# A change to a kernel

A Trainium2 kernel in Tile for eight cores. Each change is traced through the code before it is run; then its result is given, and at the end why.

## The reference

~~~python
import math
import jax, jax.numpy as jnp
from jax import lax
import numpy as np
D_MODEL = 1024
BATCH = 1
SEQ = 512
DEPTH = 1
HEAD_DIM = 64
SWA_HEADS = 8
SWA_KV_HEADS = 2
SWA_GROUP = SWA_HEADS // SWA_KV_HEADS
WINDOW = 128
DIFF_HEADS = 4
DIFF_VDIM = 2 * HEAD_DIM
BLOCK = 128
D_FF = 2816
CONV_WIDTH = 3
RMS_EPS = 1e-6
NEG_INF = -1e30
SWA_Q = SWA_HEADS * HEAD_DIM
SWA_KV = SWA_KV_HEADS * HEAD_DIM
DIFF_QK = DIFF_HEADS * 2 * HEAD_DIM
DIFF_V = DIFF_HEADS * DIFF_VDIM
IN_COLS = SWA_Q + 2 * SWA_KV + 2 * DIFF_QK + DIFF_V + 2 * D_MODEL
kernel_name = "hybrid_swa_sink_diffattn_alibi_convffn_adaln"
def _rmsnorm(x, g):
    xf = x.astype(jnp.float32)
    y = xf * lax.rsqrt(jnp.mean(xf * xf, axis=-1, keepdims=True) + RMS_EPS)
    return (y * g.astype(jnp.float32)).astype(x.dtype)
def _alibi_slopes(n):
    return jnp.array([2.0 ** (-8.0 * (i + 1) / n) for i in range(n)], dtype=jnp.float32)
def _sliding_window_attention(q, k, v, sinks, slopes):
    b, s, _, d = q.shape
    nb = s // BLOCK
    qb = q.reshape(b, nb, BLOCK, SWA_KV_HEADS, SWA_GROUP, d)
    def with_prev(t):
        tb = t.reshape(b, nb, BLOCK, SWA_KV_HEADS, d)
        prev = jnp.concatenate([jnp.zeros_like(tb[:, :1]), tb[:, :-1]], axis=1)
        return jnp.concatenate([prev, tb], axis=2)
    kb, vb = with_prev(k), with_prev(v)
    scores = jnp.einsum('bnqkgd,bnskd->bnkgqs', qb, kb).astype(jnp.float32) * (d ** -0.5)
    qi = jnp.arange(BLOCK)[:, None]
    kj = jnp.arange(2 * BLOCK)[None, :]
    delta = qi + BLOCK - kj
    key_pos = jnp.arange(nb)[:, None, None] * BLOCK - BLOCK + kj[None]
    valid = (delta >= 0) & (delta < WINDOW) & (key_pos >= 0)
    bias = -slopes[:, :, None, None] * delta.astype(jnp.float32)
    scores = jnp.where(valid[None, :, None, None], scores + bias, NEG_INF)
    sink = jnp.broadcast_to(sinks.astype(jnp.float32).reshape(SWA_KV_HEADS, SWA_GROUP, 1, 1),
                            scores.shape[:-1] + (1,))
    probs = jax.nn.softmax(jnp.concatenate([scores, sink], axis=-1), axis=-1)[..., :-1]
    out = jnp.einsum('bnkgqs,bnskd->bnqkgd', probs.astype(v.dtype), vb)
    return out.reshape(b, s, SWA_HEADS * d)
def _diff_attention(q, k, v, lam, lam_init, subln_g, slopes):
    b, s = q.shape[:2]
    nb = s // BLOCK
    qb = jnp.moveaxis(q.reshape(b, nb, BLOCK, DIFF_HEADS, 2, HEAD_DIM), 1, 0)
    key_pos = jnp.arange(s)
    scale = HEAD_DIM ** -0.5
    def block_fn(args):
        qblk, n = args
        scores = jnp.einsum('bqhmd,bshmd->bhmqs', qblk, k).astype(jnp.float32) * scale
        q_pos = n * BLOCK + jnp.arange(BLOCK)
        delta = q_pos[:, None] - key_pos[None, :]
        scores = scores - slopes[:, None, None, None] * delta.astype(jnp.float32)
        scores = jnp.where(delta >= 0, scores, NEG_INF)
        p = jax.nn.softmax(scores, axis=-1)
        a = p[:, :, 0] - lam * p[:, :, 1]
        return jnp.einsum('bhqs,bshe->bqhe', a.astype(v.dtype), v)
    out = lax.map(block_fn, (qb, jnp.arange(nb)))
    out = jnp.moveaxis(out, 0, 1).reshape(b, s, DIFF_HEADS, DIFF_VDIM)
    out = _rmsnorm(out, subln_g) * (1.0 - lam_init)
    return out.reshape(b, s, DIFF_V)
def _conv_ffn(h, w_up, conv_w, conv_b, w_down):
    u = h @ w_up
    a, g = jnp.split(u, 2, axis=-1)
    s = a.shape[1]
    ap = jnp.pad(a, ((0, 0), (CONV_WIDTH - 1, 0), (0, 0)))
    a = ap[:, 0:s] * conv_w[0] + ap[:, 1:s + 1] * conv_w[1] + ap[:, 2:s + 2] * conv_w[2] + conv_b
    return (jax.nn.gelu(a, approximate=False) * g) @ w_down
def setup_float32(seed: int = 0) -> dict:
    key = jax.random.key(0)
    ks = jax.random.split(key, 20)
    nrm = lambda k, shape, s: jax.random.normal(k, shape, jnp.float32) * s
    D = D_MODEL
    return {
        "x": nrm(ks[0], (BATCH, SEQ, D), 1.0),
        "c": nrm(ks[1], (BATCH, D), 1.0),
        "w_ada": nrm(ks[2], (DEPTH, D, 6 * D), 0.5 * D ** -0.5),
        "b_ada": nrm(ks[3], (DEPTH, 6 * D), 0.02),
        "norm1_g": 1.0 + nrm(ks[4], (DEPTH, D), 0.02),
        "w_in": nrm(ks[5], (DEPTH, D, IN_COLS), D ** -0.5),
        "swa_sinks": nrm(ks[6], (DEPTH, SWA_HEADS), 1.0),
        "diff_lambda": nrm(ks[7], (DEPTH, 4, HEAD_DIM), 0.1),
        "diff_subln_g": 1.0 + nrm(ks[8], (DEPTH, DIFF_VDIM), 0.02),
        "w_branch_swa": nrm(ks[9], (DEPTH, SWA_Q, D), SWA_Q ** -0.5),
        "w_branch_diff": nrm(ks[10], (DEPTH, DIFF_V, D), DIFF_V ** -0.5),
        "w_out": nrm(ks[11], (DEPTH, D, D), D ** -0.5),
        "norm2_g": 1.0 + nrm(ks[12], (DEPTH, D), 0.02),
        "w_up": nrm(ks[13], (DEPTH, D, 2 * D_FF), D ** -0.5),
        "conv_w": nrm(ks[14], (DEPTH, CONV_WIDTH, D_FF), CONV_WIDTH ** -0.5),
        "conv_b": nrm(ks[15], (DEPTH, D_FF), 0.02),
        "w_down": nrm(ks[16], (DEPTH, D_FF, D), D_FF ** -0.5),
        "final_g": 1.0 + nrm(ks[17], (D,), 0.02),
    }
def reference_float32(x, c, w_ada, b_ada, norm1_g, w_in, swa_sinks, diff_lambda, diff_subln_g,
              w_branch_swa, w_branch_diff, w_out, norm2_g, w_up, conv_w, conv_b, w_down, final_g):
    b, s, _ = x.shape
    sizes = [SWA_Q, SWA_KV, SWA_KV, DIFF_QK, DIFF_QK, DIFF_V, D_MODEL, D_MODEL]
    points = [int(p) for p in np.cumsum(sizes)[:-1]]
    slopes_swa = _alibi_slopes(SWA_HEADS).reshape(SWA_KV_HEADS, SWA_GROUP)
    slopes_diff = _alibi_slopes(DIFF_HEADS)
    cs = jax.nn.silu(c)
    for l in range(DEPTH):
        mod = cs @ w_ada[l] + b_ada[l]
        shift1, scale1, gate1, shift2, scale2, gate2 = [m[:, None, :] for m in jnp.split(mod, 6, axis=-1)]
        h = _rmsnorm(x, norm1_g[l]) * (1.0 + scale1) + shift1
        proj = h @ w_in[l]
        qa, ka, va, qd, kd, vd, ga, gd = jnp.split(proj, points, axis=-1)
        out_a = _sliding_window_attention(
            qa.reshape(b, s, SWA_HEADS, HEAD_DIM),
            ka.reshape(b, s, SWA_KV_HEADS, HEAD_DIM),
            va.reshape(b, s, SWA_KV_HEADS, HEAD_DIM),
            swa_sinks[l], slopes_swa)
        lam_init = 0.8 - 0.6 * math.exp(-0.3 * l)
        lp = diff_lambda[l].astype(jnp.float32)
        lam = jnp.exp(jnp.sum(lp[0] * lp[1])) - jnp.exp(jnp.sum(lp[2] * lp[3])) + lam_init
        out_d = _diff_attention(
            qd.reshape(b, s, DIFF_HEADS, 2, HEAD_DIM),
            kd.reshape(b, s, DIFF_HEADS, 2, HEAD_DIM),
            vd.reshape(b, s, DIFF_HEADS, DIFF_VDIM),
            lam, lam_init, diff_subln_g[l], slopes_diff)
        merged = (jax.nn.sigmoid(ga) * (out_a @ w_branch_swa[l])
                  + jax.nn.sigmoid(gd) * (out_d @ w_branch_diff[l]))
        x = x + gate1 * (merged @ w_out[l])
        h2 = _rmsnorm(x, norm2_g[l]) * (1.0 + scale2) + shift2
        x = x + gate2 * _conv_ffn(h2, w_up[l], conv_w[l], conv_b[l], w_down[l])
    return _rmsnorm(x, final_g)
_drawn_inputs = setup_float32
def setup_float32(seed=0):
    import zlib
    import numpy as np
    out = dict(_drawn_inputs(seed))
    spreads = {}
    factors = {'norm1_g': 8.0,
     'swa_sinks': 100.505,
     'diff_lambda': 3.973,
     'diff_subln_g': 27.309,
     'norm2_g': 8.0,
     'conv_b': 22.233,
     'final_g': 24.826}
    for name, (base, spread) in spreads.items():
        noise = np.random.default_rng([zlib.crc32(name.encode()), seed]).standard_normal(out[name].shape)
        drawn = base * np.exp(spread * noise) if base else spread * noise
        out[name] = __import__('jax').numpy.asarray(drawn.astype(out[name].dtype))
    for name, factor in factors.items():
        out[name] = (out[name] * factor).astype(out[name].dtype)
    return out
def setup_inputs():
    return {k: jnp.asarray(v).astype(jnp.bfloat16) for k, v in setup_float32(0).items()}
def reference(**inputs):
    out = reference_float32(**{k: v.astype(jnp.float32) for k, v in inputs.items()})
    return jax.tree.map(lambda v: v.astype(jnp.bfloat16), out)
~~~

## The kernel

This version passes the check below. Parts that the changes do not touch are left out, as marked.

~~~python
import ml_dtypes
import numpy as np
from concourse import mybir, bass
import concourse.tile as tile
BF = mybir.dt.bfloat16
F16 = mybir.dt.float16
F32 = mybir.dt.float32
ALU = mybir.AluOpType
ACTF = mybir.ActivationFunctionType
GROUPS = [list(range(8))]
EPS = 1e-6
ALL8 = ("core_a", "core_b", "hbm")
def input_shard_spec():
    return {
        "c": (None, ALL8),
        "w_ada": (None, ALL8, None),
        "norm2_g": (None, ALL8),
        "final_g": (ALL8,),
        "swa_sinks": (None, ("core_b", "hbm")),
        "w_branch_swa": (None, None, ALL8),
        "w_branch_diff": (None, None, ALL8),
        "w_out": (None, None, ALL8),
        "w_down": (None, None, ALL8),
    }
# ... lines 25 to 37 left out
def kernel(tc, ins, outs):
# ... lines 39 to 61 left out
    ):
        T = lambda shape, dt, name: sb.tile(shape, dt, name=name)
# ... lines 64 to 70 left out
        g_modc = T([128, 8, 8], F32, "g_modc")
# ... lines 72 to 76 left out
        xs = [T([128, 1024], BF, f"x{b}") for b in range(4)]
        wada1 = T([128, 2048], BF, "wada1")
        wada2 = T([128, 4096], BF, "wada2")
# ... lines 80 to 91 left out
        wdn = T([128, 8, 3, 128], BF, "wdn")
# ... lines 93 to 95 left out
        fgb = T([128, 128], BF, "fgb")
        idf = T([128, 128], F32, "idf")
        order, queued = [], []
        def after(inst, dep, cls):
            tc.add_manual_dep(
                inst.ins, dep.ins.name, mybir.DependencyInfo(cls, mybir.DependencyReason.DATA), reason="dma pacing")
        def D(o, i, small=False, depth=3):
            inst = nc.sync.dma_start(o, i)
            if order:
                after(inst, order[-1], mybir.DependencyClass.NoSync)
            order.append(inst)
            if not small:
                if len(queued) >= depth:
                    after(inst, queued[-depth], mybir.DependencyClass.Sync)
                queued.append(inst)
            return inst
        DA = nc.scalar.dma_start
        nc.vector.memset(rows[:], 0.0)
        nc.vector.memset(wdn[:, 7, :, :], 0.0)
        ncol = T([128, 4], F32, "ncol")
# ... lines 116 to 125 left out
        def load_rest():
# ... lines 127 to 140 left out
            for g in range(2):
                D(wg[:, :, g, :], w_in_v[:, :, bass.ds(pid * 128 + 2304 + 1024 * g, 128)])
            D(wada2[:, 0:3072], w_ada[:, 2048:5120])
            D(wba[:], ins["w_branch_swa"][0].rearrange("(k p) c -> p k c", p=128))
            D(wbd[:], ins["w_branch_diff"][0].rearrange("(k p) c -> p k c", p=128))
            D(wo[:], ins["w_out"][0].rearrange("(k p) c -> p k c", p=128))
            uoff = nc.s_assert_within(nc.sync.snap(pid * 384 - (pid >> 2) * ((pid >> 1) & 1) * (pid & 1) * 256), 0, 2432)
            D(rowsb[0:3, :], ins["conv_w"][0][:, bass.ds(uoff, 384)], True)
            D(rowsb[3:4, :], ins["conv_b"][:, bass.ds(uoff, 384)], True)
            wupv = w_up.rearrange("p k (g c) -> p k g c", g=2)
            for g in range(2):
                for k in (0, 4):
                    D(wup[:, k:k + 4, g, :], wupv[:, k:k + 4, g, bass.ds(uoff, 384)], depth=2)
            D(wada2[:, 3072:4096], w_ada[:, 5120:6144], depth=2)
            wd = ins["w_down"][0]
            wdv = wd[0:2688, :].rearrange("(r p t) c -> p r (t c)", r=7, t=3)
            for r, n in ((0, 4), (4, 3)):
                D(wdn[:, r:r + n, :, :].rearrange("p r t c -> p r (t c)"), wdv[:, r:r + n, :], depth=1)
            D(wdn[86:128, 7, :, :].rearrange("p t c -> p (t c)"), wd[2690:2816, :].rearrange("(p t) c -> p (t c)", t=3))
            D(wdn[85:86, 7, 1:3, :].rearrange("p t c -> p (t c)"), wd[2688:2690, :].rearrange("(p t) c -> p (t c)", t=2))
            D(fgb[:], ins["final_g"][:].partition_broadcast(128))
        load_rest()
        idh = T([128, 128], F16, "idh")
        idb = T([128, 128], BF, "idb")
        nc.vector.tensor_copy(idh[:], idf[:])
        nc.vector.tensor_copy(idb[:], idf[:])
        ones = T([128, 128], F16, "ones")
        nc.vector.memset(ones[:], 1.0)
        acth = T([128, 3, 514], F16, "acth")
        def rsqrt_into(dst, ssq, n, w):
            t = wk.tile([128, w], F32, name="rsq_t", bufs=4)
            nc.vector.tensor_scalar(t[:], ssq, 1.0 / n, EPS, op0=ALU.mult, op1=ALU.add)
            nc.gpsimd.tensor_tensor(dst, t[:], ncol[:, 0:w], op=ALU.pow)
        with tc.collective(replica_groups=GROUPS, shared_outs=[t[:] for t in shared], sems=len(shared)) as cc:
            sems = list(cc.sems)
            def send(dst, src):
                s = sems.pop(0)
                inc = cc.remote_dma_broadcast_einops(dst[:], src, remote_sem=s, repeat="R p f -> S p R f")
                cc.wait_inc(s, inc, acquire=[dst[:]])
            def split(pay, ssq):
                nc.vector.tensor_copy(pay[:, 256:258], ssq)
                nc.vector.tensor_tensor(pay[:, 258:260], ssq, pay[:, 256:258], op=ALU.subtract)
            def total(dst, g):
                nc.vector.tensor_reduce(
                    dst[:], g[:, :, 256:260].rearrange("p r (l b) -> p b r l", l=2), axis=mybir.AxisListType.XY, op=ALU.add)
            first = len(nc.cur_bb.bb.instructions)
            one1 = T([1, 1], BF, "one1")
            nc.vector.memset(one1[:], 1.0)
            ps_c0 = ptr.tile([128, 1], F32, name="tr")
            nc.tensor.matmul(ps_c0[:], crow[:], one1[:], start=True, stop=True)
            th = T([128, 1], F32, "th")
            nc.scalar.activation(th[:], ps_c0[:], ACTF.Tanh, scale=0.5)
            cs = T([128, 1], F32, "cs")
            nc.vector.scalar_tensor_tensor(cs[:], th[:], 1.0, ps_c0[:], op0=ALU.add, op1=ALU.mult)
            cs2 = T([128, 2], BF, "cs2")
            nc.vector.tensor_scalar(cs2[:, 0:1], cs[:], 0.5, None, op0=ALU.mult)
            nc.vector.scalar_tensor_tensor(cs2[:, 1:2], cs[:], 0.5, cs2[:, 0:1], op0=ALU.mult, op1=ALU.subtract)
            def part(w, c0, n, dst):
                ps = ptr.tile([128, n, 2], F32, name="tr")
                for c in range(n):
                    nc.tensor.matmul(ps[:, c, :], w[:, 128 * (c0 + c):128 * (c0 + c) + 128], cs2[:], start=True, stop=True)
                t = T([128, n], F32, f"part{n}")
                nc.vector.tensor_reduce(t[:], ps[:], axis=mybir.AxisListType.X, op=ALU.add)
                send(dst, t[:])
            def whole(dst, g, n, b0):
                t = T([128, n], F32, f"whole{n}")
                nc.vector.tensor_reduce(t[:], g[:].rearrange("p r c -> p c r"), axis=mybir.AxisListType.X, op=ALU.add)
                nc.vector.tensor_tensor(dst, t[:], col[:, b0:b0 + n], op=ALU.add)
            def warm(n, src, width=512):
                for _ in range(n):
                    ps = psc.tile([128, width], F32, name="sc")
                    nc.tensor.matmul(ps[:], src[:, 0:128], src[:, 0:width], start=True, stop=True)
            hT = T([128, 8, 512], F16, "hT")
            hq = T([128, 8, 256], F16, "hq")
            qd_sb = T([128, 256], F16, "qd")
            qa_sb = T([128, 256], F16, "qa")
            kd_sb = T([128, 512], F16, "kd")
            ka_sb = T([128, 512], F16, "ka")
            v_sb = T([128, 4, 192], F16, "v")
            gate = [[T([128, 256], F16, f"gate{i}{g}") for g in range(2)] for i in range(2)]
            sq_junk = T([128, 2, 512], BF, "sqj")
            mod1 = T([128, 16], F32, "mod1")
            G1 = T([128, 8], F32, "G1")
            r1 = T([128, 4], F32, "r1")
            ssq = T([128, 4, 2], F32, "ssq")
            tot = T([128, 4], F32, "tot")
            psts = {}
            def stats_s(b):
                xb = xs[b]
                nc.scalar.activation(sq_junk[:, 0, :], xb[:, 0:512], ACTF.Square, scale=1.0 / 32, accum_out=ssq[:, b, 0:1])
            def stats_v(b):
                xb = xs[b]
                nc.vector.tensor_tensor_reduce(
                    sq_junk[:, 1, :], xb[:, 512:1024], xb[:, 512:1024], 1.0 / 1024, EPS, ALU.mult, ALU.add, ssq[:, b, 1:2])
                nc.vector.tensor_tensor(tot[:, b:b + 1], ssq[:, b, 0:1], ssq[:, b, 1:2], op=ALU.add)
                nc.gpsimd.tensor_tensor(r1[:, b:b + 1], tot[:, b:b + 1], ncol[:, 0:1], op=ALU.pow)
            def turn(b):
                if b % 2 == 0:
                    psts[b // 2] = [ptr.tile([128, 4, 256], F16, name="tr") for _ in range(2)]
                pst = psts[b // 2]
                xr = wk.tile([128, 1024], F16, name="xr")
                nc.vector.tensor_scalar(xr[:], xs[b][:], r1[:, b:b + 1], None, op0=ALU.mult)
                o = 128 * (b % 2)
                for c in range(8):
                    nc.tensor.transpose(pst[c // 4][:, c % 4, o:o + 128], xr[:, 128 * c:128 * c + 128], idh[:])
            def hidden(h, cs):
                for c in cs:
                    o = hT[:, c, 256 * h:256 * h + 256]
                    i = psts[h][c // 4][:, c % 4, :]
                    if c >= 4:
                        nc.scalar.activation(o, i, ACTF.Identity, scale=G1[:, c:c + 1], bias=mod1[:, c:c + 1])
                    else:
                        nc.vector.tensor_scalar(o, i, G1[:, c:c + 1], mod1[:, c:c + 1], op0=ALU.mult, op1=ALU.add)
            def own_cols(h, ks=(0, 4)):
                for k in ks:
                    nc.vector.tensor_copy(hq[:, k:k + 4, 128 * h:128 * h + 128], hT[:, k:k + 4, bass.ds(qoff[h], 128)])
            def proj_kd(h):
                s = slice(256 * h, 256 * h + 256)
                ps = pmm.tile([128, 256], F32, name="mm")
                for k in (0, 4, 1, 5, 2, 6, 3, 7):
                    nc.tensor.matmul(ps[:], wkd[:, k, :], hT[:, k, s], start=(k == 0), stop=(k == 7))
                nc.scalar.copy(kd_sb[:, s], ps[:])
            kas = {}
            def ka_mm(h):
                ps = kas[h] = pmm.tile([128, 256], F32, name="mm")
                for k in range(8):
                    nc.tensor.matmul(ps[:], wka[:, k, :, :], hT[:, k, 256 * h:256 * h + 256], start=(k == 0), stop=(k == 7))
            def ka_copy(h):
                nc.vector.tensor_copy(ka_sb[:, 256 * h:256 * h + 256], kas[h][:])
            def proj_q(dst, w, s):
                ps = pmm.tile([128, s.stop - s.start], F32, name="mm")
                for k in range(8):
                    nc.tensor.matmul(ps[:], w[:, k, :], hq[:, k, s], start=(k == 0), stop=(k == 7))
                nc.scalar.mul(dst[:, s], ps[:], -0.125)
            def proj_v(h, copy, bs=(0, 1)):
                for b in bs:
                    ps = pmm.tile([128, 192], F32, name="mm")
                    for k in range(8):
                        nc.tensor.matmul(
                            ps[:], hT[:, k, 256 * h + 128 * b:256 * h + 128 * b + 128], wv[:, k, :], start=(k == 0), stop=(k == 7))
                    copy(v_sb[:, 2 * h + b, :], ps[:])
            def gates(h, g):
                ps = pmm.tile([128, 256], F32, name="mm")
                for k in range(8):
                    nc.tensor.matmul(ps[:], wg[:, k, g, :], hT[:, k, 256 * h:256 * h + 256], start=(k == 0), stop=(k == 7))
                return lambda: nc.scalar.activation(gate[h][g][:], ps[:], ACTF.Tanh, scale=0.5)
# ... lines 287 to 290 left out
            def attention_constants():
                nc.vector.tensor_scalar(nsnk[:], snk[:], -1.0, None, op0=ALU.mult)
                lprod = T([128, 2, 64], F32, "lprod")
                lsum = T([128, 2], F32, "lsum")
                for i in range(2):
                    nc.vector.tensor_tensor_reduce(
                        lprod[:, i, :], lamr[:, 2 * i, :], lamr[:, 2 * i + 1, :], 1.0, 0.0, ALU.mult, ALU.add, lsum[:, i:i + 1])
                lexp = T([128, 2], F32, "lexp")
                nc.scalar.activation(lexp[:], lsum[:], ACTF.Exp)
                nc.vector.scalar_tensor_tensor(nlam[:], lexp[:, 1:2], -0.2, lexp[:, 0:1], op0=ALU.add, op1=ALU.subtract)
            def norm_columns():
                ps_r2 = ptr.tile([128, 2], BF, name="tr")
                nc.tensor.transpose(ps_r2[:], rows2[:], idb[0:2, 0:2])
                nc.vector.tensor_copy(col2[:], ps_r2[:])
                nc.vector.tensor_scalar(slg[:], col2[:, 1:2], 0.8, None, op0=ALU.mult)
            class Attention:
                def __init__(self, h):
# ... lines 308 to 320 left out
                    self.negm, self.l, self.z, self.es = (
                        wk.tile([128, n], F32, name=i) for i, n in (("negm", 4), ("l", 4), ("z", 4), ("es", 2)))
                    self.P, self.dg, self.ps, self.pt, self.s = {}, {}, {}, {}, {}
                def scores(self, u):
                    q, k, nb, init, n = self.units[u]
                    self.ps[u] = psc.tile([128, n], F32, name="sc")
                    nc.tensor.matmul(self.ps[u][:], q, k, start=True, stop=True)
                def soft_v(self, u):
                    q, k, nb, init, n = self.units[u]
                    s = self.s[u] = wk.tile([128, 512], F32, name="s", bufs=3)
                    negm = self.negm[:, u:u + 1]
                    nc.vector.tensor_tensor_reduce(s[:, 0:n], self.ps[u][:], nb, 1.0, init, ALU.add, ALU.min, negm)
                def soft_s(self, u):
                    n, s, negm = self.units[u][4], self.s[u], self.negm[:, u:u + 1]
                    p = self.P[u] = wk.tile([128, 512], F16, name=f"p{u}")
                    nc.scalar.activation(p[:, 0:n], s[:, 0:n], ACTF.Exp, scale=-1.0, bias=negm, accum_out=self.l[:, u:u + 1])
                    if u >= 2:
                        nc.scalar.activation(self.es[:, u - 2:u - 1], nsnk[:, u - 2:u - 1], ACTF.Exp, scale=-1.0, bias=negm)
                def diag(self, us):
# ... lines 340 to 345 left out
                    for u in us:
                        d = self.dg[u] = wk.tile([128, 128], F16, name="dg", bufs=6)
# ... lines 348 to 351 left out
                def turned(self, us, scalar):
                    n = self.nd if us[0] == 0 else self.na
                    ps = psc.tile([128, n // 128, 128], F32, name="sc")
                    for kb in range(n // 128):
                        for i, u in enumerate(us):
                            nc.tensor.matmul(
                                ps[:, kb, :], self.P[u][:, 128 * kb:128 * kb + 128], self.dg[u][:],
                                start=(i == 0), stop=(i == len(us) - 1))
                    pt = self.pt[us[0]] = wk.tile([128, 4, 128], F16, name="pt", bufs=3)
                    (nc.scalar.copy if scalar else nc.vector.tensor_copy)(pt[:, 0:n // 128, :], ps[:])
                def value_d(self):
                    ps, n = ptr.tile([128, 128], F32, name="tr"), self.nd // 128
                    for kb in range(n):
                        nc.tensor.matmul(ps[:], self.pt[0][:, kb, :], v_sb[:, kb, 64:192], start=(kb == 0), stop=(kb == n - 1))
                    osq = wk.tile([128, 128], F32, name="osq")
                    oss = wk.tile([128, 1], F32, name="oss")
                    nc.scalar.activation(osq[:], ps[:], ACTF.Square, accum_out=oss[:])
                    self.od = wk.tile([128, 128], F16, name="od")
                    nc.vector.tensor_copy(self.od[:], ps[:])
                    rr = self.rr = wk.tile([128, 1], F32, name="rr")
                    rsqrt_into(rr[:], oss[:], 128, 1)
                def value_a(self):
                    ps, n = ptr.tile([128, 128], F32, name="tr"), self.na // 128
                    for kb in range(n):
                        for e in range(2):
                            nc.tensor.matmul(
                                ps[64 * e:64 * e + 64, :], v_sb[:, self.ka0 // 128 + kb, 0:64], self.pt[2 + e][:, kb, :],
                                start=(kb == 0), stop=(kb == n - 1))
                    nc.scalar.copy(self.pay[:, 0:128], ps[:])
                def finish_d(self):
                    dr = wk.tile([128, 128], F16, name="dg", bufs=6)
                    nc.vector.tensor_scalar(dr[:], idh[:], self.rr[:], None, op0=ALU.mult)
                    ps = ptr.tile([128, 128], F32, name="tr")
                    nc.tensor.matmul(ps[:], self.od[:], dr[:], start=True, stop=True)
                    nc.vector.tensor_scalar(self.pay[:, 128:256], ps[:], slg[:], None, op0=ALU.mult)
            bps = {}
            def branch_mm(h, g):
                ps = bps[h, g] = pmm.tile([128, 2, 128], F32, name="mm")
                for k in range(4):
                    rhs = g_att[h][:, :, 128 * g:128 * g + 128].rearrange("p (j r) c -> p r j c", j=2)[:, k]
                    nc.tensor.matmul(ps[:], (wba, wbd)[g][:, k, :], rhs, start=(k == 0), stop=(k == 3))
            def branch(h):
                t = []
                for g in range(2):
                    tt = wk.tile([128, 256], F16, name=f"br{g}")
                    nc.vector.scalar_tensor_tensor(
                        tt[:], gate[h][g][:], 1.0, bps[h, g][:].rearrange("p j c -> p (j c)"), op0=ALU.add, op1=ALU.mult)
                    t.append(tt)
                mg = T([128, 256], F16, f"mg{h}")
                nc.vector.tensor_tensor(mg[:], t[0][:], t[1][:], op=ALU.add)
                send(g_mrg[h], mg[:])
            onesf = T([128, 128], F32, "onesf")
            nc.vector.memset(onesf[:], 1.0)
            g1h = T([128, 1], F32, "g1h")
            G2 = T([128, 1], F32, "G2")
            cw = T([128, 3, 4], F32, "cw")
            sh2h = T([128, 8], F16, "sh2h")
            upb = T([128, 6], F32, "upb")
            cbp = T([128, 3], F32, "cbp")
            g2b = T([128, 128], F32, "g2b")
            x1T = T([128, 512], BF, "x1T")
            xT = T([128, 512], BF, "xT")
            x1r = T([128, 4, 128], BF, "x1r")
            ops = {}
            def out_mm(h):
                ps = pmm.tile([128, 256], F32, name="mm")
                for k in range(8):
                    nc.tensor.matmul(ps[:], wo[:, k, :], g_mrg[h][:, k, :], start=(k == 0), stop=(k == 7))
                ops[h] = ps
            def out_proj(h):
                s = slice(256 * h, 256 * h + 256)
                ps = ops[h]
                nc.vector.scalar_tensor_tensor(x1T[:, s], ps[:], g1h[:], xT[:, s], op0=ALU.mult, op1=ALU.add)
                pay = T([128, 260], BF, f"x1p{h}")
                nc.scalar.activation(pay[:, 0:256], x1T[:, s], ACTF.Identity, scale=G2[:])
                sqs = wk.tile([128, 256], BF, name="x1sqb")
                nc.vector.tensor_tensor(sqs[:], x1T[:, s], x1T[:, s], op=ALU.mult)
                ps_s = ptr.tile([128, 2], F32, name="tr")
                for b in range(2):
                    nc.tensor.matmul(ps_s[:, b:b + 1], sqs[:, 128 * b:128 * b + 128], ones[:, 0:1], start=True, stop=True)
                split(pay, ps_s[:])
                send(g_x1[h], pay[:])
            r2b = [T([128, 256], F32, "r2b0"), T([128, 256], F16, "r2b1")]
            h2 = hT[:, :, 0:256].bitcast(BF)
            r2s = {}
            def norm2(h):
                tot = wk.tile([128, 2], F32, name="n2t")
                total(tot, g_x1[h])
                r2s[h] = T([128, 2], F32, f"n2r{h}")
                rsqrt_into(r2s[h][:], tot[:], 1024, 2)
            def spread(h):
                ps = ptr.tile([128, 256], F32, name="tr")
                for b in range(2):
                    d = wk.tile([128, 128], F32, name="dgf")
                    nc.vector.tensor_scalar(d[:], idf[:], r2s[h][:, b:b + 1], None, op0=ALU.mult)
                    nc.tensor.matmul(ps[:, 128 * b:128 * b + 128], onesf[:], d[:], start=True, stop=True)
                nc.scalar.copy(r2b[h][:], ps[:])
            actT = [[T([128, 256], BF, f"act{i}{t}") for t in range(3)] for i in range(2)]
            ups = {}
            def up_mm(h, t, between=None):
                pss = ups[h, t] = []
                for pool, name in ((pmm, "mm"), (psc, "sc")):
                    g = len(pss)
                    if g and between:
                        between()
                    ps = pool.tile([128, 256], F32, name=name)
                    for k in range(8):
                        x = g_x1[0][:, k, 0:256] if h == 0 else h2[:, k, :]
                        nc.tensor.matmul(ps[:], wup[:, k, g, t:384:3], x, start=(k == 0), stop=(k == 7))
                    pss.append(ps)
            c0s, ges, ggs = {}, {}, {}
            def up_a(h, t):
                a = acth[:, t, 256 * h + 2:256 * h + 258]
                if h == 0:
                    nc.vector.tensor_tensor(a, ups[h, t][0][:], r2b[0][:], op=ALU.mult)
                else:
                    nc.scalar.copy(a, ups[h, t][0][:])
                c0s[h, t] = wk.tile([128, 256], F16, name="c0")
                if h == 0:
                    nc.scalar.mul(c0s[h, t][:], a, cw[:, t, 2:3])
                else:
                    nc.vector.tensor_scalar(c0s[h, t][:], a, cw[:, t, 2:3], None, op0=ALU.mult)
            def up_b(h, t):
                o = 256 * h
                c1 = wk.tile([128, 256], F16, name="c1")
                nc.vector.scalar_tensor_tensor(
                    c1[:], acth[:, t, o + 1:o + 257], cw[:, t, 1:2], c0s[h, t][:], op0=ALU.mult, op1=ALU.add)
                c2 = wk.tile([128, 256], F16, name="c2")
                nc.vector.scalar_tensor_tensor(
                    c2[:], acth[:, t, o:o + 256], cw[:, t, 0:1], c1[:], op0=ALU.mult, op1=ALU.add)
                ges[h, t] = wk.tile([128, 256], F16, name="ge")
                nc.scalar.activation(ges[h, t][:], c2[:], ACTF.Gelu, bias=cbp[:, t:t + 1])
                ggs[h, t] = ups[h, t][1]
                if h == 0:
                    ggs[h, t] = wk.tile([128, 256], F32, name="gg")
                    nc.vector.tensor_tensor(ggs[h, t][:], ups[h, t][1][:], r2b[0][:], op=ALU.mult)
            def up_c(h, t):
                nc.vector.scalar_tensor_tensor(
                    actT[h][t][:], ggs[h, t][:], upb[:, 3 + t:4 + t], ges[h, t][:], op0=ALU.add, op1=ALU.mult)
                send(g_act[h][t], actT[h][t][:])
            def scale_h2(c):
                (nc.vector if c < 4 else nc.gpsimd).tensor_tensor(
                    h2[:, c:c + 2, :], g_x1[1][:, c:c + 2, 0:256],
                    r2b[1][:].unsqueeze(1).broadcast_to([128, 2, 256]), op=ALU.mult)
            dps = {}
            def down_mm(h, t):
                if t == 0:
                    dps[h] = [pmm.tile([128, 128], F32, name="mm") for _ in range(2)]
                for b in range(2):
                    for r in range(8):
                        nc.tensor.matmul(
                            dps[h][b][:], g_act[h][t][:, r, 128 * b:128 * b + 128], wdn[:, r, t, :],
                            start=(t == 0 and r == 0), stop=(t == 2 and r == 7))
            def down(h):
                pss = dps[h]
                t2 = wk.tile([128, 2, 128], F32, name="dn_t")
                for b in range(2):
                    nc.vector.tensor_tensor(t2[:, b, :], pss[b][:], g2b[:], op=ALU.mult)
                x2 = wk.tile([128, 2, 128], F32, name="x2")
                nc.vector.tensor_tensor(x2[:], t2[:], x1r[:, 2 * h:2 * h + 2, :], op=ALU.add)
                pay = T([128, 260], BF, f"fin{h}")
                nc.vector.tensor_tensor(
                    pay[:, 0:256].rearrange("p (b c) -> p b c", b=2), x2[:], fgb[:].unsqueeze(1).broadcast_to([128, 2, 128]), op=ALU.mult)
                junk = wk.tile([128, 128], F32, name="fjunk")
                fss = wk.tile([128, 2], F32, name="fss")
                for b in range(2):
                    nc.scalar.activation(junk[:], x2[:, b, :], ACTF.Square, accum_out=fss[:, b:b + 1])
                split(pay, fss[:])
                send(g_fin[h], pay[:])
            def final(h):
                tot = wk.tile([128, 2], F32, name="fnt")
                total(tot, g_fin[h])
                rf = wk.tile([128, 2], F32, name="fnr")
                rsqrt_into(rf[:], tot[:], 1024, 2)
                for b in range(2):
                    o = wk.tile([128, 8, 128], BF, name="fo", bufs=3)
                    src = g_fin[h][:, :, 128 * b:128 * b + 128]
                    row = 256 * h + 128 * b
                    nc.vector.tensor_scalar(o[:], src, rf[:, b:b + 1], None, op0=ALU.mult)
                    (nc.sync, nc.scalar)[b].dma_start(out[row:row + 128, :], o[:].rearrange("p r c -> p (r c)"))
            def own_x():
                ps = ptr.tile([128, 512], BF, name="tr")
                for b in range(4):
                    nc.vector.tensor_copy(xown[:, b, :], xs[b][:, bass.ds(doff, 128)])
                    nc.tensor.transpose(ps[:, 128 * b:128 * b + 128], xown[:, b, :], idb[:])
                nc.vector.tensor_copy(xT[:], ps[:])
            def second_mod():
                modb = T([128, 3, 8], F32, "modb")
                whole(modb[:].rearrange("p s c -> p (s c)"), g_modb, 24, 16)
                own = T([128, 3], F32, "own")
                nc.vector.tensor_copy(own[:], modb[:, :, bass.ds(pid_v, 1)].rearrange("p s o -> p (s o)"))
                nc.vector.tensor_scalar(g1h[:], own[:, 0:1], 0.5, None, op0=ALU.mult)
                nc.vector.scalar_tensor_tensor(G2[:], own[:, 2:3], 1.0, col2[:, 0:1], op0=ALU.add, op1=ALU.mult)
                nc.vector.tensor_copy(sh2h[:], modb[:, 1, :])
            def third_mod():
                modc = T([128, 8], F32, "modc")
                whole(modc[:], g_modc, 8, 40)
                own2 = T([128, 1], F32, "own2")
                nc.vector.tensor_copy(own2[:], modc[:, bass.ds(pid_v, 1)])
                dgg = T([128, 128], F32, "dgg")
                nc.vector.tensor_scalar(dgg[:], idf[:], own2[:], None, op0=ALU.mult)
                ops["dgg"] = dgg
            def third_mod_spread():
                dgg = ops["dgg"]
                ps = ptr.tile([128, 128], F32, name="tr")
                nc.tensor.matmul(ps[:], onesf[:], dgg[:], start=True, stop=True)
                nc.scalar.copy(g2b[:], ps[:])
            def conv_columns():
                ps = ptr.tile([128, 3, 4], BF, name="tr")
                for t in range(3):
                    nc.tensor.transpose(ps[:, t, :], rowsb[:, t:384:3], idb[0:4, 0:4])
                nc.vector.tensor_copy(cw[:], ps[:])
            def up_bias():
                ps = ptr.tile([128, 6], F32, name="tr")
                for g in range(2):
                    for t in range(3):
                        for k in range(8):
                            nc.tensor.matmul(
                                ps[:, 3 * g + t:3 * g + t + 1], wup[:, k, g, t:384:3], sh2h[:, k:k + 1],
                                start=(k == 0), stop=(k == 7))
                ops["upb"] = ps
            def up_bias_done():
                nc.vector.tensor_copy(upb[:], ops["upb"][:])
                nc.vector.tensor_reduce(cbp[:], cw[:, :, 0:3], axis=mybir.AxisListType.X, op=ALU.add)
                nc.vector.tensor_tensor(cbp[:], cbp[:], upb[:, 0:3], op=ALU.mult)
                nc.vector.tensor_tensor(cbp[:], cbp[:], cw[:, :, 3], op=ALU.add)
                nc.vector.tensor_scalar(acth[:, :, 0:2], upb[:, 0:3].unsqueeze(2).broadcast_to([128, 3, 2]), -1.0, None, op0=ALU.mult)
            def row_x1():
                ps = ptr.tile([128, 4, 128], BF, name="tr")
                for b in range(4):
                    nc.tensor.transpose(ps[:, b, :], x1T[:, 128 * b:128 * b + 128], idb[:])
                nc.vector.tensor_copy(x1r[:], ps[:])
            part(wada1, 0, 16, g_mod)
            warm(3, xs[0])
            stats_s(0)
            stats_v(0)
            stats_s(1)
            stats_v(1)
            col = T([128, 64], F32, "col")
            ps_rows = ptr.tile([128, 64], BF, name="tr")
            nc.tensor.transpose(ps_rows[:], rows[:], idb[0:64, 0:64])
            warm(1, xs[0])
            nc.scalar.copy(col[:], ps_rows[:])
            turn(0)
            turn(1)
            stats_s(2)
            whole(mod1[:], g_mod, 16, 0)
            nc.vector.scalar_tensor_tensor(G1[:], mod1[:, 8:16], 1.0, col[:, 48:56], op0=ALU.add, op1=ALU.mult)
            warm(2, xs[0])
            hidden(0, (0, 4, 1, 5))
            stats_v(2)
# ... lines 603 to 606 left out
            own_cols(0)
            warm(1, xs[0])
            proj_q(qd_sb, wqd, slice(0, 128))
            turn(2)
# ... lines 611 to 616 left out
            hidden(1, range(8))
            warm(1, xs[0])
            attention_constants()
            norm_columns()
# ... lines 621 to 626 left out
            proj_q(qd_sb, wqd, slice(128, 256))
            a0.turned((0, 1), False)
            a1.scores(0)
            a1.scores(1)
# ... lines 631 to 644 left out
            proj_v(0, nc.vector.tensor_copy)
            a1.turned((0, 1), True)
            a0.value_d()
            ka_mm(1)
            a0.diag((2, 3))
            a0.turned((2,), False)
            a0.turned((3,), True)
            ka_copy(1)
            proj_v(1, nc.scalar.copy, (0,))
            a0.value_a()
            a0.finish_d()
            send(g_att[0], a0.pay[:])
            a1.scores(2)
            a1.scores(3)
# ... lines 659 to 662 left out
            a1.soft_s(3)
            part(wada2, 0, 24, g_modb)
            a1.value_d()
            gate00 = gates(0, 0)
            gate01 = gates(0, 1)
            a1.diag((2, 3))
            a1.turned((2,), False)
            a1.turned((3,), True)
            gate00()
            gate10 = gates(1, 0)
            a1.value_a()
            a1.finish_d()
            send(g_att[1], a1.pay[:])
            gate01()
            gate10()
# ... lines 678 to 680 left out
            branch_mm(0, 0)
            branch_mm(0, 1)
            branch(0)
            gates(1, 1)()
            gjunk = T([128, 1], F32, "gjunk")
            nc.scalar.activation(gjunk[:], gate[1][1][:, 0:1], ACTF.Gelu)
            branch_mm(1, 0)
            branch_mm(1, 1)
            branch(1)
            part(wada2, 24, 8, g_modc)
            up_bias()
            out_mm(0)
            out_proj(0)
            up_bias_done()
            third_mod()
            third_mod_spread()
            out_mm(1)
            norm2(0)
            up_mm(0, 0, lambda: out_proj(1))
            spread(0)
            up_mm(0, 1)
            up_a(0, 0)
            norm2(1)
            up_b(0, 0)
            spread(1)
            up_mm(0, 2)
            up_a(0, 1)
            up_c(0, 0)
            for c in range(0, 8, 2):
                scale_h2(c)
            up_b(0, 1)
            up_a(0, 2)
            up_c(0, 1)
            up_mm(1, 0)
            up_b(0, 2)
            up_mm(1, 1)
            up_a(1, 0)
            up_c(0, 2)
            up_b(1, 0)
            row_x1()
            up_mm(1, 2)
            up_a(1, 1)
            up_c(1, 0)
            up_b(1, 1)
            for t in range(3):
                down_mm(0, t)
            up_a(1, 2)
            up_c(1, 1)
            up_b(1, 2)
            up_c(1, 2)
            down(0)
            for t in range(3):
                down_mm(1, t)
            down(1)
            final(0)
            final(1)
        last = {}
        for inst in nc.cur_bb.bb.instructions[first:]:
# ... lines 739 to 741 left out
            if e in last:
                tc.add_manual_dep(
# ... lines 744 to 747 left out
~~~

## The check

Each version is built for the chip and then run in the instruction-level simulator with its race detector on. The run must end, and the outputs must be finite and agree with the reference within bounds. A version can fail by a data race, a semaphore race, a deadlock, NaN or inf, wrong values, a read of memory that it has not written, or a refusal by the build. The simulator fills memory that was never written with NaN and refuses most reads of bytes that still belong to an earlier tile. Tile gives a tile its slot at its first write; tiles of one tag take their slots in the order in which the code first writes them, while other ready work may be reordered; a deadlock over slots is found when the kernel is built.

## Change 1, to the kernel above

~~~diff
--- before.py
+++ after.py
@@ -177,9 +177,9 @@
                 s = sems.pop(0)
                 inc = cc.remote_dma_broadcast_einops(dst[:], src, remote_sem=s, repeat="R p f -> S p R f")
                 cc.wait_inc(s, inc, acquire=[dst[:]])
-            def split(pay, ssq):
-                nc.vector.tensor_copy(pay[:, 256:258], ssq)
-                nc.vector.tensor_tensor(pay[:, 258:260], ssq, pay[:, 256:258], op=ALU.subtract)
+            def split(pay, ms):
+                nc.vector.tensor_scalar(pay[:, 256:258], ms, EPS / 8, None, op0=ALU.add)
+                nc.vector.scalar_tensor_tensor(pay[:, 258:260], ms, EPS / 8, pay[:, 256:258], op0=ALU.add, op1=ALU.subtract)
             def total(dst, g):
                 nc.vector.tensor_reduce(
                     dst[:], g[:, :, 256:260].rearrange("p r (l b) -> p b r l", l=2), axis=mybir.AxisListType.XY, op=ALU.add)
@@ -400,18 +400,17 @@
                 mg = T([128, 256], F16, f"mg{h}")
                 nc.vector.tensor_tensor(mg[:], t[0][:], t[1][:], op=ALU.add)
                 send(g_mrg[h], mg[:])
-            onesf = T([128, 128], F32, "onesf")
-            nc.vector.memset(onesf[:], 1.0)
+            over = T([128, 1], F16, "over")
+            nc.vector.memset(over[:], 1.0 / 1024)
             g1h = T([128, 1], F32, "g1h")
             G2 = T([128, 1], F32, "G2")
             cw = T([128, 3, 4], F32, "cw")
             sh2h = T([128, 8], F16, "sh2h")
             upb = T([128, 6], F32, "upb")
             cbp = T([128, 3], F32, "cbp")
-            g2b = T([128, 128], F32, "g2b")
+            g2b = T([128, 128], F16, "g2b")
             x1T = T([128, 512], BF, "x1T")
             xT = T([128, 512], BF, "xT")
-            x1r = T([128, 4, 128], BF, "x1r")
             ops = {}
             def out_mm(h):
                 ps = pmm.tile([128, 256], F32, name="mm")
@@ -428,23 +427,23 @@
                 nc.vector.tensor_tensor(sqs[:], x1T[:, s], x1T[:, s], op=ALU.mult)
                 ps_s = ptr.tile([128, 2], F32, name="tr")
                 for b in range(2):
-                    nc.tensor.matmul(ps_s[:, b:b + 1], sqs[:, 128 * b:128 * b + 128], ones[:, 0:1], start=True, stop=True)
+                    nc.tensor.matmul(ps_s[:, b:b + 1], sqs[:, 128 * b:128 * b + 128], over[:], start=True, stop=True)
                 split(pay, ps_s[:])
                 send(g_x1[h], pay[:])
-            r2b = [T([128, 256], F32, "r2b0"), T([128, 256], F16, "r2b1")]
+            r2b = [T([128, 256], F16, f"r2b{h}") for h in range(2)]
             h2 = hT[:, :, 0:256].bitcast(BF)
             r2s = {}
             def norm2(h):
                 tot = wk.tile([128, 2], F32, name="n2t")
                 total(tot, g_x1[h])
                 r2s[h] = T([128, 2], F32, f"n2r{h}")
-                rsqrt_into(r2s[h][:], tot[:], 1024, 2)
+                nc.gpsimd.tensor_tensor(r2s[h][:], tot[:], ncol[:, 0:2], op=ALU.pow)
             def spread(h):
                 ps = ptr.tile([128, 256], F32, name="tr")
                 for b in range(2):
-                    d = wk.tile([128, 128], F32, name="dgf")
-                    nc.vector.tensor_scalar(d[:], idf[:], r2s[h][:, b:b + 1], None, op0=ALU.mult)
-                    nc.tensor.matmul(ps[:, 128 * b:128 * b + 128], onesf[:], d[:], start=True, stop=True)
+                    d = wk.tile([128, 128], F16, name="dgf")
+                    nc.vector.tensor_scalar(d[:], idh[:], r2s[h][:, b:b + 1], None, op0=ALU.mult)
+                    nc.tensor.matmul(ps[:, 128 * b:128 * b + 128], ones[:], d[:], start=True, stop=True)
                 nc.scalar.copy(r2b[h][:], ps[:])
             actT = [[T([128, 256], BF, f"act{i}{t}") for t in range(3)] for i in range(2)]
             ups = {}
@@ -497,34 +496,31 @@
             def down_mm(h, t):
                 if t == 0:
                     dps[h] = [pmm.tile([128, 128], F32, name="mm") for _ in range(2)]
+                    for b in range(2):
+                        o = 256 * h + 128 * b
+                        nc.tensor.matmul(dps[h][b][:], x1T[:, o:o + 128], idb[:], start=True, stop=False)
                 for b in range(2):
                     for r in range(8):
                         nc.tensor.matmul(
                             dps[h][b][:], g_act[h][t][:, r, 128 * b:128 * b + 128], wdn[:, r, t, :],
-                            start=(t == 0 and r == 0), stop=(t == 2 and r == 7))
+                            start=False, stop=(t == 2 and r == 7))
             def down(h):
                 pss = dps[h]
-                t2 = wk.tile([128, 2, 128], F32, name="dn_t")
-                for b in range(2):
-                    nc.vector.tensor_tensor(t2[:, b, :], pss[b][:], g2b[:], op=ALU.mult)
-                x2 = wk.tile([128, 2, 128], F32, name="x2")
-                nc.vector.tensor_tensor(x2[:], t2[:], x1r[:, 2 * h:2 * h + 2, :], op=ALU.add)
                 pay = T([128, 260], BF, f"fin{h}")
-                nc.vector.tensor_tensor(
-                    pay[:, 0:256].rearrange("p (b c) -> p b c", b=2), x2[:], fgb[:].unsqueeze(1).broadcast_to([128, 2, 128]), op=ALU.mult)
                 junk = wk.tile([128, 128], F32, name="fjunk")
                 fss = wk.tile([128, 2], F32, name="fss")
                 for b in range(2):
-                    nc.scalar.activation(junk[:], x2[:, b, :], ACTF.Square, accum_out=fss[:, b:b + 1])
+                    nc.vector.tensor_tensor(pay[:, 128 * b:128 * b + 128], pss[b][:], fgb[:], op=ALU.mult)
+                    nc.scalar.activation(junk[:], pss[1 - b][:], ACTF.Square, scale=1.0 / 32, accum_out=fss[:, 1 - b:2 - b])
                 split(pay, fss[:])
                 send(g_fin[h], pay[:])
             def final(h):
                 tot = wk.tile([128, 2], F32, name="fnt")
                 total(tot, g_fin[h])
                 rf = wk.tile([128, 2], F32, name="fnr")
-                rsqrt_into(rf[:], tot[:], 1024, 2)
+                nc.gpsimd.tensor_tensor(rf[:], tot[:], ncol[:, 0:2], op=ALU.pow)
                 for b in range(2):
-                    o = wk.tile([128, 8, 128], BF, name="fo", bufs=3)
+                    o = wk.tile([128, 8, 128], BF, name="fo", bufs=4)
                     src = g_fin[h][:, :, 128 * b:128 * b + 128]
                     row = 256 * h + 128 * b
                     nc.vector.tensor_scalar(o[:], src, rf[:, b:b + 1], None, op0=ALU.mult)
@@ -548,13 +544,13 @@
                 whole(modc[:], g_modc, 8, 40)
                 own2 = T([128, 1], F32, "own2")
                 nc.vector.tensor_copy(own2[:], modc[:, bass.ds(pid_v, 1)])
-                dgg = T([128, 128], F32, "dgg")
-                nc.vector.tensor_scalar(dgg[:], idf[:], own2[:], None, op0=ALU.mult)
+                dgg = T([128, 128], F16, "dgg")
+                nc.vector.tensor_scalar(dgg[:], idh[:], own2[:], None, op0=ALU.mult)
                 ops["dgg"] = dgg
             def third_mod_spread():
                 dgg = ops["dgg"]
                 ps = ptr.tile([128, 128], F32, name="tr")
-                nc.tensor.matmul(ps[:], onesf[:], dgg[:], start=True, stop=True)
+                nc.tensor.matmul(ps[:], ones[:], dgg[:], start=True, stop=True)
                 nc.scalar.copy(g2b[:], ps[:])
             def conv_columns():
                 ps = ptr.tile([128, 3, 4], BF, name="tr")
@@ -576,11 +572,9 @@
                 nc.vector.tensor_tensor(cbp[:], cbp[:], upb[:, 0:3], op=ALU.mult)
                 nc.vector.tensor_tensor(cbp[:], cbp[:], cw[:, :, 3], op=ALU.add)
                 nc.vector.tensor_scalar(acth[:, :, 0:2], upb[:, 0:3].unsqueeze(2).broadcast_to([128, 3, 2]), -1.0, None, op0=ALU.mult)
-            def row_x1():
-                ps = ptr.tile([128, 4, 128], BF, name="tr")
-                for b in range(4):
-                    nc.tensor.transpose(ps[:, b, :], x1T[:, 128 * b:128 * b + 128], idb[:])
-                nc.vector.tensor_copy(x1r[:], ps[:])
+            def gate_down(engine, r, n):
+                w = wdn[:, r:r + n, :, :].rearrange("p r t c -> p (r t) c")
+                engine.tensor_tensor(w, w, g2b[:].unsqueeze(1).broadcast_to([128, 3 * n, 128]), op=ALU.mult)
             part(wada1, 0, 16, g_mod)
             warm(3, xs[0])
             stats_s(0)
@@ -684,23 +678,28 @@
             gates(1, 1)()
             gjunk = T([128, 1], F32, "gjunk")
             nc.scalar.activation(gjunk[:], gate[1][1][:, 0:1], ACTF.Gelu)
+            part(wada2, 24, 8, g_modc)
             branch_mm(1, 0)
             branch_mm(1, 1)
             branch(1)
-            part(wada2, 24, 8, g_modc)
             up_bias()
             out_mm(0)
-            out_proj(0)
-            up_bias_done()
             third_mod()
             third_mod_spread()
+            gate_down(nc.gpsimd, 0, 1)
+            out_proj(0)
             out_mm(1)
+            out_proj(1)
+            up_bias_done()
+            gate_down(nc.vector, 4, 2)
+            gate_down(nc.vector, 6, 2)
             norm2(0)
-            up_mm(0, 0, lambda: out_proj(1))
+            warm(6, xs[0])
+            up_mm(0, 0)
             spread(0)
             up_mm(0, 1)
+            norm2(1)
             up_a(0, 0)
-            norm2(1)
             up_b(0, 0)
             spread(1)
             up_mm(0, 2)
@@ -717,15 +716,17 @@
             up_a(1, 0)
             up_c(0, 2)
             up_b(1, 0)
-            row_x1()
+            gate_down(nc.gpsimd, 1, 1)
             up_mm(1, 2)
             up_a(1, 1)
             up_c(1, 0)
+            gate_down(nc.gpsimd, 2, 1)
             up_b(1, 1)
             for t in range(3):
                 down_mm(0, t)
             up_a(1, 2)
             up_c(1, 1)
+            gate_down(nc.gpsimd, 3, 1)
             up_b(1, 2)
             up_c(1, 2)
             down(0)
~~~

### Trace

1. The diff, hunk by hunk.
   - `split`: adds `EPS / 8` and reads `ms` instead of `ssq`; writes pay columns 256:260.
   - Constants: `onesf` is replaced by `over` (F16, 1/1024), `g2b` becomes F16, `x1r` is removed.
   - `out_proj`: the statistics matmul uses `over[:]`.
   - `r2b` becomes F16 twice; `norm2` uses the pow directly; `spread` uses F16 `dgf`, `idh`, `ones`.
   - `down_mm`: one extra matmul per b seeds the bank with x1; the r loop uses `start=False`.
   - `down`: reads the PSUM pair directly; no `g2b`, no `x1r`.
   - `final`: pow directly; `fo` goes to 4 bufs.
   - `third_mod`, `third_mod_spread`: F16 `dgg`, `ones`.
   - `row_x1` is replaced by `gate_down`, an in-place multiply of `wdn[:, r:r+n]`.
   - Schedule: `part(wada2, 24, 8, g_modc)` and `third_mod` move up, `up_bias_done` moves down, `warm(6)` is added, and six `gate_down` calls are placed.

2. Does the epsilon still add up? Each of 8 cores sends `ms + EPS/8` as a bf16 high part and a residue. `total` sums over r and l, giving the mean plus EPS. For `out_proj` the 1/1024 comes from `over`, and 1/1024 is a power of two, exact in F16. For `down` it is `scale=1.0 / 32` inside the Square. Both `norm2` and `final` then need only the pow. The residue instruction has one PSUM tensor input (`ms`) and one SBUF input (`pay`), within the limit of one PSUM tensor that the Trainium skill's PSUM page states; in `down`, `ms` is SBUF. This closes.

3. The new names. `over` is memset before `out_proj`; `idh` and `ones` are written just after `load_rest()`. `sqs` BF against an F16 vector is the same dtype pair as before. No remaining printed line reads `onesf`, `x1r` or `rsq`-style scaling in `final`. `rsqrt_into` is still used by `value_d`.

4. Is the seed matmul right? `x1T[:, o:o+128]` is [128 own columns, 128 tokens]. With `idb` moving, the output is [tokens, columns], matching the down product's layout. `o = 256*h + 128*b` gives 0, 128, 256, 384. `start=True` clears the bits of that tile's bank, and the 24 following matmuls accumulate; b=0 and b=1 are separate tiles, so separate banks. The last has `stop` at t=2, r=7. x1T is written by both `out_proj` calls earlier. The sum is x1 + act·wdn, so it is right exactly when every `wdn` row block already carries gate2.

5. `down` reads each bank from VectorE and ScalarE: at trip 0 the vector reads `pss[0]` and the scalar reads `pss[1]`, then they swap. Could the two meet in a bank? Tile orders same-bank pairs of two engines within a tensor, so the swap waits. `fss[:, 1:2]` is written at trip 0 and `fss[:, 0:1]` at trip 1; both exist before `split`.

6. `gate_down` operands: `w` is [128, 3n, 128] BF in SBUF, `g2b` broadcast to the same shape, both legal for VectorE and GpSimd since no PSUM is involved. `g2b[p, c]` = sum over k of 1·diag(own2)[k, c] = own2[c], so each column c gets its own gate. `g2b` is written by `third_mod_spread`, which precedes every `gate_down`. Block 7 has its unloaded rows zeroed by the memset, so they stay 0. The `wdn` loads are traced earlier, so each multiply follows its load.

7. Slots of tag `tr`. New order: `up_bias` opens one, `third_mod_spread` a second, `out_proj(0)` a third, `out_proj(1)` a fourth, and only then does `up_bias_done` read the first. Previously `up_bias_done` came after `out_proj(0)`. With two slots dealt strictly in turn and each engine held to code order, the third tile's matmul would wait for the `upb` copy, which stands behind `split` on VectorE. The pool's `bufs` stand in lines left out, and so does part of the loop over `last` that adds manual dependencies. With three slots taken from a free pool, the fourth tile can reuse the spread tile after `nc.scalar.copy(g2b...)`. This can be neither closed nor established from the printed lines; it stays a conditional risk.

8. `pmm` and `psc`: `out_mm(0)`, then `out_mm(1)` after `out_proj(0)`, then `up_mm(0, 0)` after `out_proj(1)`; at most two `mm` tiles are live. `warm(6)` writes `sc` tiles that nobody reads, so each is released by its own matmul. The removed `between` callback leaves no wait behind.

9. Sends: the g_modc part now pops a semaphore before `branch(1)`'s send. Every core runs the same code, and each `send` passes the same `s` to its write and its `wait_inc`, so the pairing holds.

10. Now the coverage of the gate, block by block, against the first reader. `down_mm(0, t)` reads `wdn[:, r, t, :]` for r = 0..7 and t = 0..2.
    - r=0: `gate_down(nc.gpsimd, 0, 1)`, before `out_proj(0)`.
    - r=4,5 and 6,7: the two VectorE calls, before `norm2(0)`.
    - r=1: after `up_b(1, 0)`, ahead of the down loop.
    - r=2: after `up_c(1, 0)`, ahead of it too.
    - r=3: `gate_down(nc.gpsimd, 3, 1)` stands after `for t in range(3): down_mm(0, t)`, `up_a(1, 2)` and `up_c(1, 1)`.

11. Could Tile move the r=3 multiply ahead of the first-half reads? The access history makes the multiply a write after those reads, so it waits for `down_mm(0, ...)` at r=3. The three matmuls per b therefore take w_down as loaded, without gate2. `down_mm(1, ...)` comes later and sees all eight blocks gated. For tokens 0..255 the result is x1 + gate2·(seven blocks) + 1·(block 3).

12. How large is that? Block 3 holds 384 of the 2816 FFN rows. `mod` has a spread around 0.3 (0.5·rms of silu(c)), so the block enters at weight 1 instead of about 0.3, sometimes with the wrong sign. `norm2_g` is scaled by 8, so a and g are near 8 in size and the FFN product is in the tens, far above x1. The error of about one times block 3 (a root-share of 0.37 of the FFN sum) is comparable with the whole gated sum. The final norm does not remove it, since the direction changes. All values stay finite.

13. Weighing. The ungated block 3 in the first half is certain on every schedule, since the program-order dependency fixes it. The `tr` slot cycle of step 7 would be met earlier, at the build, but rests on slots dealt strictly in turn and on an unprinted slot count. No unordered access or unwritten read was found. The forecast is a run that ends, with finite outputs that differ from the reference over rows 0..255.

Verdict before the run: it gives wrong values (chance of passing: 4 in 100).

### Result

The version gave wrong values.

~~~text
AssertionError: relative error 6.430819e-01 > 2e-2
assert 0.6430818951778785 < 0.02
~~~

## Trying a fix

Steps 10 and 11 found it: `gate_down(nc.gpsimd, 3, 1)` follows `down_mm(0, t)`, so rows 0..255 take block 3 ungated, giving relative error 6.430819e-01 against the bound 2e-2. The multiply must precede the first reader; every other block already does.

~~~diff
--- before.py
+++ after.py
@@ -722,4 +722,5 @@
             up_c(1, 0)
             gate_down(nc.gpsimd, 2, 1)
+            gate_down(nc.gpsimd, 3, 1)
             up_b(1, 1)
             for t in range(3):
@@ -727,5 +728,4 @@
             up_a(1, 2)
             up_c(1, 1)
-            gate_down(nc.gpsimd, 3, 1)
             up_b(1, 2)
             up_c(1, 2)
~~~

All eight blocks of `wdn` are now gated exactly once before `down_mm(0, 0)`, and both halves read the same weights. The call adds no tile and no semaphore, so slot counts and space stay as they were in a version that built and ran to its end. The remaining risk is accuracy: the gated weights are rounded to bf16 once more and `g2b` is F16, which should cost well under 2e-2. Chance of passing: 93 in 100.

The patched version passed the check.

The run confirms the cause: with block 3 scaled before `down_mm(0, 0)`, the outputs agree within the bound; the patched version was not run on a chip. The patch cures the fault and keeps the whole change. It gives up only the late place of that multiply: the first-half reads of block 3 now wait for it, where before it waited for them. The printed code shows no other block scaled late.

## Why change 1 failed

The deciding rule is that dependences follow the order of the code. It comes from how Tile tracks accesses: a write that stands after reads of the same bytes is kept behind them as a write after read, so every block must be scaled ahead of its first reader in the code. Before the change the loaded `wdn` was not rewritten, and `down` multiplied the finished sums by `g2b`, so the place of the gate could not split one sum. A chip running the failing order would compute the same wrong sum.

The trace in hindsight. The forecast was right. Steps 10 and 11 decided it: the table of blocks against the first reader, then the dependence that keeps block 3 late. Step 8 says "at most two `mm` tiles are live". That holds for the stretch it lists, but at `down_mm(0, 0)` there are three: the `mm` tile of `up_mm(1, 2)`, still unread until `up_a(1, 2)`, and the two of `dps[0]`. Step 7 left the `tr` slots open, as their count stands in left-out lines. The result settles that doubt, since the version was built and ran to a comparison, and the patched version passes with the same `tr` order. Step 12's gate size is an estimate that no run measured.

To carry over. When a scale is moved from a result into weights multiplied in place, list each weight block's scaling call against the first matmul that reads it: Tile preserves a late write as a write after read and raises no error.
